# Handling of the post-norm scale at the layer boundary of the two-layer hybrid encoder (PSUM spread, SBUF copy, residual update)

A Trainium2 kernel in Tile, reviewed for correctness before it was run.

## The reference

~~~python
import math, functools
import jax, jax.numpy as jnp
from jax import lax
import numpy as np
D_MODEL = 1024
BATCH = 1
SEQ = 1024
DEPTH = 2
DEC_BATCH = 1
DEC_SEQ = 32
PAST_LEN = 1024
CHUNK = 64
HEAD_DIM = 64
A_WIDTH = 256
A_GROUPS = 4
A_GROUP_DIM = A_WIDTH // A_GROUPS
A_CHUNK = 128
B_HEADS = 8
B_KV_HEADS = 2
B_GROUP = B_HEADS // B_KV_HEADS
B_WIDTH = B_HEADS * HEAD_DIM
B_KV_WIDTH = B_KV_HEADS * HEAD_DIM
B_WINDOW = 128
B_PREV = B_WINDOW // CHUNK
C_HEADS = 4
C_WIDTH = C_HEADS * HEAD_DIM
C_PREV = 8
C_REACH = C_PREV * CHUNK
C_REL_CLIP = 128
T5_BUCKETS = 32
T5_MAX_DIST = 128
MIX_WIDTH = A_WIDTH + B_WIDTH + C_WIDTH
PROJ_SIZES = [A_WIDTH, A_WIDTH, A_WIDTH,
              B_WIDTH, B_KV_WIDTH, B_KV_WIDTH, B_WIDTH,
              C_WIDTH, C_WIDTH, C_WIDTH, C_WIDTH]
PROJ_SPLITS = [int(s) for s in np.cumsum(PROJ_SIZES)[:-1]]
IN_WIDTH = int(sum(PROJ_SIZES))
RMS_EPS = 1e-6
NEG_INF = -1e30
kernel_name = "hybrid_streaming_encoder_step"
def rmsnorm(x, g):
    x32 = x.astype(jnp.float32)
    y = x32 * lax.rsqrt(jnp.mean(x32 * x32, axis=-1, keepdims=True) + RMS_EPS)
    return (y * g.astype(jnp.float32)).astype(x.dtype)
def t5_bucket(rel):
    half = T5_BUCKETS // 2
    max_exact = half // 2
    ret = jnp.where(rel > 0, half, 0)
    n = jnp.abs(rel)
    nf = jnp.maximum(n, 1).astype(jnp.float32)
    large = max_exact + (jnp.log(nf / max_exact) / math.log(T5_MAX_DIST / max_exact)
                         * (half - max_exact)).astype(jnp.int32)
    large = jnp.minimum(large, half - 1)
    return ret + jnp.where(n < max_exact, n, large)
def t5_bias_block(table, rel):
    b = table[t5_bucket(rel)].astype(jnp.float32)
    tq, l = rel.shape
    return jnp.transpose(b, (2, 0, 1)).reshape(B_KV_HEADS, B_GROUP, tq, l)
def c_bias_block(table, rel):
    idx = jnp.clip(rel, -C_REL_CLIP, C_REL_CLIP) + C_REL_CLIP
    b = table[idx].astype(jnp.float32)
    return jnp.transpose(b, (2, 0, 1))[:, None]
def band_rel(tq, length, n_past):
    return jnp.arange(length)[None, :] - n_past - jnp.arange(tq)[:, None]
def band_gather(x, n_prev):
    s = x.shape[1]
    n = s // CHUNK
    xp = jnp.pad(x, ((0, 0), (n_prev * CHUNK, 0), (0, 0), (0, 0)))
    idx = jnp.arange(n)[:, None] * CHUNK + jnp.arange((n_prev + 1) * CHUNK)[None, :]
    return xp[:, idx]
def band_valid(n, n_prev):
    length = (n_prev + 1) * CHUNK
    return (jnp.arange(n)[:, None] * CHUNK - n_prev * CHUNK + jnp.arange(length)[None, :]) >= 0
def block_attention(q, k, v, bias, valid, sinks):
    s = jnp.einsum('bnqhgd,bnlhd->bnhgql', q, k).astype(jnp.float32) * (HEAD_DIM ** -0.5) + bias
    if valid is not None:
        s = jnp.where(valid[None, :, None, None, None, :], s, NEG_INF)
    if sinks is None:
        p = jax.nn.softmax(s, axis=-1)
    else:
        sink = sinks.astype(jnp.float32).reshape(bias.shape[0], bias.shape[1], 1, 1)
        m = jnp.maximum(jnp.max(s, axis=-1, keepdims=True), sink)
        e = jnp.exp(s - m)
        p = e / (jnp.sum(e, axis=-1, keepdims=True) + jnp.exp(sink - m))
    return jnp.einsum('bnhgql,bnlhd->bnqhgd', p.astype(v.dtype), v)
def band_attention_prompt(q, k, v, n_prev, kv_heads, bias_fn, sinks, keep):
    bn, s, _ = q.shape
    n = s // CHUNK
    group = q.shape[-1] // (kv_heads * HEAD_DIM)
    qb = q.reshape(bn, n, CHUNK, kv_heads, group, HEAD_DIM)
    kh = k.reshape(bn, s, kv_heads, HEAD_DIM)
    vh = v.reshape(bn, s, kv_heads, HEAD_DIM)
    length = (n_prev + 1) * CHUNK
    bias = bias_fn(band_rel(CHUNK, length, n_prev * CHUNK))
    o = block_attention(qb, band_gather(kh, n_prev), band_gather(vh, n_prev),
                        bias, band_valid(n, n_prev), sinks)
    keep = min(keep, s)
    return o.reshape(bn, s, -1), kh[:, s - keep:], vh[:, s - keep:]
def band_attention_sample(q, k, v, cache_k, cache_v, kv_heads, bias_fn, sinks):
    bn, t, _ = q.shape
    group = q.shape[-1] // (kv_heads * HEAD_DIM)
    qb = q.reshape(bn, 1, t, kv_heads, group, HEAD_DIM)
    kn = k.reshape(bn, t, kv_heads, HEAD_DIM)
    vn = v.reshape(bn, t, kv_heads, HEAD_DIM)
    kk = jnp.concatenate([cache_k.astype(kn.dtype), kn], axis=1)[:, None]
    vv = jnp.concatenate([cache_v.astype(vn.dtype), vn], axis=1)[:, None]
    lc = cache_k.shape[1]
    bias = bias_fn(band_rel(t, lc + t, lc))
    o = block_attention(qb, kk, vv, bias, None, sinks)
    return o.reshape(bn, t, -1), kn, vn
def mixer_a(au, av, az, g_v, ws, bs, chunk_len):
    bn, s, _ = au.shape
    n = s // chunk_len
    vn = rmsnorm(av, g_v)
    shp = (bn, n, chunk_len, A_GROUPS, A_GROUP_DIM)
    w = jnp.tril(ws[:, :chunk_len, :chunk_len])
    mix = (jnp.einsum('gts,bnsgd->bntgd', w, vn.reshape(shp))
           + jnp.transpose(bs[:, :chunk_len])[None, None, :, :, None])
    y = (au.reshape(shp) * mix).reshape(bn, s, A_WIDTH)
    return y * jax.nn.silu(az), vn
def mixer_inputs(x, g_pre, w_in):
    h = rmsnorm(x, g_pre)
    return jnp.split(h @ w_in, PROJ_SPLITS, axis=-1)
def mixer_output(x, ya, yb, yc, w_out, g_post):
    y = jnp.concatenate([ya, yb, yc], axis=-1) @ w_out
    return x + rmsnorm(y, g_post)
def setup_inputs(seed: int = 0) -> dict:
    key = jax.random.key(seed)
    ks = jax.random.split(key, 18)
    b_keep = min(B_WINDOW, PAST_LEN)
    c_keep = min(C_REACH, PAST_LEN)
    nrm = jax.random.normal
    f32 = jnp.float32
    return {
        "x_prompt": nrm(ks[0], (BATCH, SEQ, D_MODEL), f32),
        "x_sample": nrm(ks[1], (DEC_BATCH, DEC_SEQ, D_MODEL), f32),
        "cache_b_k": nrm(ks[2], (DEPTH, DEC_BATCH, b_keep, B_KV_HEADS, HEAD_DIM), f32),
        "cache_b_v": nrm(ks[3], (DEPTH, DEC_BATCH, b_keep, B_KV_HEADS, HEAD_DIM), f32),
        "cache_c_k": nrm(ks[4], (DEPTH, DEC_BATCH, c_keep, C_HEADS, HEAD_DIM), f32),
        "cache_c_v": nrm(ks[5], (DEPTH, DEC_BATCH, c_keep, C_HEADS, HEAD_DIM), f32),
        "g_pre": 1.0 + 0.05 * nrm(ks[6], (DEPTH, D_MODEL), f32),
        "g_post": 1.0 + 0.05 * nrm(ks[7], (DEPTH, D_MODEL), f32),
        "w_in": nrm(ks[8], (DEPTH, D_MODEL, IN_WIDTH), f32) * D_MODEL ** -0.5,
        "w_out": nrm(ks[9], (DEPTH, MIX_WIDTH, D_MODEL), f32) * MIX_WIDTH ** -0.5,
        "a_norm_g": 1.0 + 0.05 * nrm(ks[10], (DEPTH, A_WIDTH), f32),
        "a_ws": nrm(ks[11], (DEPTH, A_GROUPS, A_CHUNK, A_CHUNK), f32) * A_CHUNK ** -0.5,
        "a_bs": 1.0 + 0.05 * nrm(ks[12], (DEPTH, A_GROUPS, A_CHUNK), f32),
        "b_sinks": nrm(ks[13], (DEPTH, B_HEADS), f32),
        "c_rel_bias": 0.1 * nrm(ks[14], (DEPTH, 2 * C_REL_CLIP + 1, C_HEADS), f32),
        "t5_bias": 0.1 * nrm(ks[15], (T5_BUCKETS, B_HEADS), f32),
    }
def reference(x_prompt, x_sample, cache_b_k, cache_b_v, cache_c_k, cache_c_v,
              g_pre, g_post, w_in, w_out, a_norm_g, a_ws, a_bs, b_sinks,
              c_rel_bias, t5_bias):
    t5_fn = functools.partial(t5_bias_block, t5_bias)
    xp, xs = x_prompt, x_sample
    bkp, bvp, ckp, cvp = [], [], [], []
    bks, bvs, cks, cvs, avs = [], [], [], [], []
    for l in range(DEPTH):
        c_fn = functools.partial(c_bias_block, c_rel_bias[l])
        au, av, az, bq, bk, bv, bz, cq, ck, cv, cz = mixer_inputs(xp, g_pre[l], w_in[l])
        ya, _ = mixer_a(au, av, az, a_norm_g[l], a_ws[l], a_bs[l], A_CHUNK)
        yb, kb, vb = band_attention_prompt(bq, bk, bv, B_PREV, B_KV_HEADS, t5_fn, b_sinks[l], B_WINDOW)
        yc, kc, vc = band_attention_prompt(cq, ck, cv, C_PREV, C_HEADS, c_fn, None, C_REACH)
        xp = mixer_output(xp, ya, yb * jax.nn.silu(bz), yc * jax.nn.silu(cz), w_out[l], g_post[l])
        bkp.append(kb); bvp.append(vb); ckp.append(kc); cvp.append(vc)
        au, av, az, bq, bk, bv, bz, cq, ck, cv, cz = mixer_inputs(xs, g_pre[l], w_in[l])
        ya, va = mixer_a(au, av, az, a_norm_g[l], a_ws[l], a_bs[l], xs.shape[1])
        yb, kb, vb = band_attention_sample(bq, bk, bv, cache_b_k[l], cache_b_v[l], B_KV_HEADS, t5_fn, b_sinks[l])
        yc, kc, vc = band_attention_sample(cq, ck, cv, cache_c_k[l], cache_c_v[l], C_HEADS, c_fn, None)
        xs = mixer_output(xs, ya, yb * jax.nn.silu(bz), yc * jax.nn.silu(cz), w_out[l], g_post[l])
        bks.append(kb); bvs.append(vb); cks.append(kc); cvs.append(vc); avs.append(va)
    return (xp, xs,
            jnp.stack(bkp), jnp.stack(bvp), jnp.stack(ckp), jnp.stack(cvp),
            jnp.stack(bks), jnp.stack(bvs), jnp.stack(cks), jnp.stack(cvs), jnp.stack(avs))
_drawn_inputs = setup_inputs
def setup_inputs(seed=0):
    import zlib
    import numpy as np
    out = dict(_drawn_inputs(seed))
    spreads = {}
    factors = {'b_sinks': 8.0, 'c_rel_bias': 7.789, 't5_bias': 3.957}
    for name, (base, spread) in spreads.items():
        noise = np.random.default_rng([zlib.crc32(name.encode()), seed]).standard_normal(out[name].shape)
        drawn = base * np.exp(spread * noise) if base else spread * noise
        out[name] = __import__('jax').numpy.asarray(drawn.astype(out[name].dtype))
    for name, factor in factors.items():
        out[name] = (out[name] * factor).astype(out[name].dtype)
    return out
~~~

## The kernel before

This version deadlocked:

~~~text
DeadlockException: Deadlock detected!
Tile pspt_1280_6618 (needed by I-6619, InstMatmult from kernel.py::256) is waiting for a slot of tag 'pt' of pool 'pp' (bufs=1); all of that tag's slots are held by pspt_1256_6461.
If the tiles on a line above must be live at the same time, raise bufs= for their tag or give some of them another tag.
  line 909, in kernel: with tile.TileContext(nc) as tc:
~~~

~~~python
from collections import deque
from contextlib import ExitStack
import concourse.bass as bass
import concourse.tile as tile
from concourse import mybir
from concourse._compat import with_exitstack
from concourse.masks import make_identity
F32 = mybir.dt.float32
F32R = mybir.dt.float32r
AF = mybir.ActivationFunctionType
ALU = mybir.AluOpType
PSUM = bass.MemoryType.PSUM
L = 2
D = 1024
SEQ = 1024
NS = 32
NT = SEQ + NS
KB = 8
TOK = ((0, 384), (384, 384), (768, 288))
EPS = 1e-6
NEG = -1e30
BIG = 3e38
BLOCKS = (
    ["bk", "bv"] + [f"bq{i}" for i in range(4)] + ["av0", "av1", "ck0", "cv0", "cq0"]
    + ["bz0", "bz1", "ck1", "cv1", "cq1", "au0", "au1", "az0", "az1", "bz2", "bz3", "cz0", "cz1"]
)
BIDX = {n: i for i, n in enumerate(BLOCKS)}
NB_Q = {"b": 0, "c": 4, "a": 6}
FB_W = 383
FC_W = 767
T5_STARTS = (8, 12, 16, 23, 32, 46, 64, 91)
RATIO = 0.6
@with_exitstack
def encoder(
    ctx: ExitStack,
    tc: tile.TileContext,
    xT: bass.AP,
    w: bass.AP,
    wo: bass.AP,
    gs: bass.AP,
    cbk: bass.AP,
    cbv: bass.AP,
    cck: bass.AP,
    ccv: bass.AP,
    aws: bass.AP,
    abias: bass.AP,
    ag: bass.AP,
    sinks: bass.AP,
    crel: bass.AP,
    t5: bass.AP,
    onehot: bass.AP,
    o_y: bass.AP,
    o_bk: bass.AP,
    o_bv: bass.AP,
    o_ck: bass.AP,
    o_cv: bass.AP,
    o_av: bass.AP,
):
    nc = tc.nc
    pe, act, dve, pool, dma = nc.tensor, nc.scalar, nc.vector, nc.gpsimd, nc.sync
    ctx.enter_context(tc.manual_schedule())
    cp = ctx.enter_context(tc.tile_pool(name="cp", bufs=1))
    wp = ctx.enter_context(tc.tile_pool(name="wp", bufs=1))
    pp = ctx.enter_context(tc.tile_pool(name="pp", bufs=1, space=PSUM))
    dr = ctx.enter_context(tc.tile_pool(name="dr", bufs=1, space=bass.MemoryType.DRAM))
    uid = [0]
    def tl(shape, tag, bufs, dt=F32):
        uid[0] += 1
        return wp.tile(shape, dt, tag=tag, name=f"{tag}_{uid[0]}", bufs=bufs)
    def ps(shape, tag, bufs):
        uid[0] += 1
        return pp.tile(shape, F32, tag=tag, name=f"ps{tag}_{uid[0]}", bufs=bufs)
    def tmp():
        return tl([128, 384], "tmp", 5)
    def ps_d():
        return ps([128, 384], "d", 2)
    def ps_s():
        return ps([128, 1024], "S", 2)
    def ps_t():
        return ps([128, 512], "pt", 1)
    def ps_v():
        return ps([128, 512], "pv", 1)
    hh = [cp.tile([128, KB, T], F32R, name=f"hh{t}") for t, (_, T) in enumerate(TOK)]
    hl = [cp.tile([128, KB, T], F32R, name=f"hl{t}") for t, (_, T) in enumerate(TOK)]
    Y = cp.tile([128, KB, NT], F32, name="Y")
    R = cp.tile([128, NT], F32, name="R")
    ident = cp.tile([128, 128], F32, name="ident")
    ones = cp.tile([128, 1], F32, name="ones")
    mhalf = cp.tile([128, 4], F32, name="mhalf")
    g_sb = cp.tile([128, L, 2, KB], F32, name="g_sb")
    wt = cp.tile([128, 4, 128], F32, name="wt")
    bsb = cp.tile([128, 2, 128], F32, name="bsb")
    gab = cp.tile([128, 256], F32, name="gab")
    sinkb = cp.tile([128, 8], F32, name="sinkb")
    nsink = cp.tile([128, 8], F32, name="nsink")
    sk4 = cp.tile([128, 4, 2, 2], F32, name="sk4")
    ssk = cp.tile([128, 4], F32, name="ssk")
    fb_d = dr.tile([8, FB_W], F32, name="fb_d")
    fc_d = [dr.tile([4, FC_W], F32, name=f"fc_d{l}") for l in range(L)]
    x1_d = [dr.tile([128, KB, NT], F32, name=f"x1_d{l}") for l in range(L - 1)]
    entries = []
    for l in range(L):
        entries.append(("w", l, "bk", (0, 1)))
        entries.append(("w", l, "bv", (0, 1, 2)))
        entries.append(("w", l, "bk", (2,)))
        for n in BLOCKS[2:]:
            entries.append(("w", l, n, (0, 1, 2)))
        for t in range(3):
            for d in range(8):
                entries.append(("o", l, d if t % 2 == 0 else 7 - d, (t,)))
    NH = 2 * len(entries)
    raw, whi, wlo = {}, {}, {}
    def load_half(h):
        if h >= NH or h in raw:
            return
        kind, l, n, _ = entries[h // 2]
        src = w[l, BIDX[n]] if kind == "w" else wo[l, n]
        raw[h] = tl([128, 4, 128], "wraw", 3)
        a = 4 * (h % 2)
        dma.dma_start(raw[h], src[:, a : a + 4, :])
    def split_half(h):
        if h >= NH or h in whi:
            return
        load_half(h)
        r = raw[h]
        whi[h] = tl([128, 4, 128], "whi", 3, F32R)
        wlo[h] = tl([128, 4, 128], "wlo", 3, F32R)
        act.activation(whi[h], r, AF.Copy)
        dve.tensor_tensor(wlo[h], r, whi[h].bitcast(F32), ALU.subtract)
        load_half(h + 3)
    queue = deque()
    urgent = deque()
    done = set()
    credit = [0.0]
    def put(cost, fn, needs=(), marker=None):
        queue.append((cost, needs, fn, marker))
    def step():
        cost, needs, fn, marker = queue.popleft()
        assert all(n in done for n in needs), (needs,)
        fn()
        if marker:
            done.add(marker)
        return cost
    def pump(ns):
        credit[0] += ns
        while queue and all(n in done for n in queue[0][1]):
            if credit[0] < queue[0][0] * 0.5:
                break
            credit[0] -= step()
        credit[0] = min(credit[0], 2000.0)
    def drain_to(markers):
        while not all(m in done for m in markers):
            step()
    def rms_r(sq, scale):
        st = ps_v()
        for c in range(3):
            pe.matmul(st[:, c : c + 1], sq[:, 128 * c : 128 * c + 128], ones, start=True, stop=True)
        r = tl([128, 4], "r", 3)
        dve.tensor_scalar(r[:, 0:3], st[:, 0:3], scale, EPS, op0=ALU.mult, op1=ALU.add)
        pool.tensor_tensor(r[:, 0:3], r[:, 0:3], mhalf[:, 0:3], ALU.pow)
        return r
    def spread(r, t):
        T = TOK[t][1]
        rb = ps_t()
        for c in range(3):
            n = min(128, T - 128 * c)
            pe.matmul(rb[:, 128 * c : 128 * c + n], r[:, c : c + 1].to_broadcast([128, 128]),
                      ident[:, :n], start=True, stop=True)
        return rb
    def sq_tile(t):
        sq = tl([128, 384], "sq", 2)
        if TOK[t][1] < 384:
            pool.memset(sq[:, TOK[t][1] :], 0.0)
        return sq
    def sq_add(sq, src, T, first, eng):
        if first:
            act.activation(sq[:, :T], src, AF.Square)
        else:
            s = tmp()
            act.activation(s[:, :T], src, AF.Square)
            eng.tensor_tensor(sq[:, :T], sq[:, :T], s[:, :T], ALU.add)
    def h_split(l, t, k):
        a, T = TOK[t]
        src = Y[:, k, a : a + T]
        g = g_sb[:, l, 0, k : k + 1]
        act.activation(hh[t][:, k, :], src, AF.Copy, scale=g)
        dve.scalar_tensor_tensor(hl[t][:, k, :], src, g, hh[t][:, k, :].bitcast(F32),
                                 op0=ALU.mult, op1=ALU.subtract)
    def pre_items(l, t, sq):
        a, T = TOK[t]
        box = {}
        def p3():
            box["r"] = rms_r(sq[0], 1.0 / D)
        def p4():
            rb = spread(box["r"], t)
            act.activation(R[:, a : a + T], rb[:, :T], AF.Copy)
        return p3, p4
    def dense_half(dst, e, t, half, rhs_h, rhs_l):
        T = TOK[t][1]
        h = 2 * e + half
        for kk in range(4):
            k = 4 * half + kk
            pairs = ((whi[h], rhs_h), (whi[h], rhs_l), (wlo[h], rhs_h))
            for i, (a, b) in enumerate(pairs):
                pe.matmul(dst[:, :T], a[:, kk, :], b[t][:, k, :],
                          start=(k == 0 and i == 0), stop=(k == 7 and i == 2))
    st = {}
    def evac(l, n, t, d):
        a, T = TOK[t]
        p = d[:, :T]
        r = R[:, a : a + T]
        br, ty = n[0], n[1]
        i = int(n[2]) if len(n) > 2 else 0
        if ty == "q":
            dve.scalar_tensor_tensor(Y[:, NB_Q[br] + i, a : a + T], p, 0.125, r, op0=ALU.mult, op1=ALU.mult)
        elif ty == "k":
            kt = st[f"kk{n}"]
            raw_k = tmp()
            dve.tensor_tensor(raw_k[:, :T], p, r, ALU.mult)
            P = min(T, SEQ - a)
            act.activation(kt[:, 0, a : a + P], raw_k[:, :P], AF.Copy)
            pool.tensor_tensor(kt[:, 1, a : a + P], raw_k[:, :P], kt[:, 0, a : a + P].bitcast(F32), ALU.subtract)
            if t == 2:
                dve.tensor_copy(st[f"ks{n}"], raw_k[:, 256:288])
            out, first = (o_bk[l], 896) if br == "b" else (o_ck[l, i], 512)
            lo = max(a, first)
            if lo < a + T:
                dma.dma_start(out[:, lo - first : a + T - first], raw_k[:, lo - a : T])
        elif ty == "v" and br != "a":
            v = tmp()
            dve.tensor_tensor(v[:, :T], p, r, ALU.mult)
            out, first = (o_bv[l], 896) if br == "b" else (o_cv[l, i], 512)
            lo = max(a, first)
            if lo < a + T:
                dma.dma_start(out[:, lo - first : a + T - first], v[:, lo - a : T])
            urgent.append(lambda: v_transpose(n, t, v))
        elif ty == "v":
            dve.tensor_tensor(Y[:, 6 + i, a : a + T], p, r, ALU.mult)
        elif ty == "u":
            u = tmp()
            dve.tensor_tensor(u[:, :T], p, r, ALU.mult)
            pool.tensor_tensor(Y[:, 6 + i, a : a + T], Y[:, 6 + i, a : a + T], u[:, :T], ALU.mult)
        else:
            z, th = tmp(), tmp()
            b = NB_Q[br] + i
            dve.scalar_tensor_tensor(z[:, :T], p, 0.5, r, op0=ALU.mult, op1=ALU.mult)
            act.activation(th[:, :T], z[:, :T], AF.Tanh)
            dve.scalar_tensor_tensor(z[:, :T], th[:, :T], 1.0, z[:, :T], op0=ALU.add, op1=ALU.mult)
            pool.tensor_tensor(Y[:, b, a : a + T], Y[:, b, a : a + T], z[:, :T], ALU.mult)
    def v_transpose(n, t, v):
        a, T = TOK[t]
        vt = st[f"vv{n}"]
        nt = min(T, SEQ - a) // 128
        pt = ps_t()
        for c in range(nt):
            pe.transpose(pt[:, 128 * c : 128 * c + 128], v[:, 128 * c : 128 * c + 128], ident)
        if t == 2:
            pe.transpose(pt[:NS, 256:384], v[:, 256:288], ident)
        t0 = a // 128
        src = pt[:, : 128 * nt].rearrange("p (c j d) -> p c j d", c=nt, j=2)
        hi = vt[:, t0 : t0 + nt, :, 0, :]
        act.activation(hi, src, AF.Copy)
        dve.tensor_tensor(vt[:, t0 : t0 + nt, :, 1, :], src, hi.bitcast(F32), ALU.subtract)
        if t == 2:
            act.activation(st[f"vs{n}"][:NS, :], pt[:NS, 256:384], AF.Copy)
    class Unit:
        def __init__(self, l, br, pair, qp):
            self.l, self.br, self.pair, self.qp = l, br, pair, qp
            self.t0 = 2 * qp
            W = 1 if br == "b" else 4
            self.W = W
            self.lo = [max(0, self.t0 + q - W) for q in (0, 1)]
            self.n = [self.t0 + q - self.lo[q] + 1 for q in (0, 1)]
            common = list(range(self.lo[1], self.t0 + 1))
            slots = [(k, k) for k in common]
            slots.append((self.lo[0] if self.lo[0] < self.lo[1] else None, self.t0 + 1))
            chunks = [slots[i : i + 2] for i in range(0, len(slots), 2)]
            self.groups = [(j, c, i == 0, i == len(chunks) - 1) for j in (0, 1) for i, c in enumerate(chunks)]
            self.k = "bk" if br == "b" else f"ck{pair}"
            self.v = "bv" if br == "b" else f"cv{pair}"
            self.blk = NB_Q[br] + pair
            self.s = {}
            self.pt = {}
        def Q(self):
            c = 256 * self.qp
            src = Y[:, self.blk, c : c + 256]
            self.qh = tl([128, 256], "qh", 2, F32R)
            self.ql = tl([128, 256], "ql", 2, F32R)
            act.activation(self.qh, src, AF.Copy)
            pool.tensor_tensor(self.ql, src, self.qh.bitcast(F32), ALU.subtract)
        def mm_s(self, dst, j, q, c0, c1):
            kt = st["kk" + self.k]
            lo = 128 * self.lo[q]
            sl = slice(64 * j, 64 * j + 64)
            qs = slice(128 * q, 128 * q + 128)
            yield lambda: pe.matmul(dst, self.qh[sl, qs], kt[sl, 0, lo + c0 : lo + c1], start=True, stop=False)
            yield lambda: pe.matmul(dst, self.qh[sl, qs], kt[sl, 1, lo + c0 : lo + c1], start=False, stop=False)
            yield lambda: pe.matmul(dst, self.ql[sl, qs], kt[sl, 0, lo + c0 : lo + c1], start=False, stop=True)
        def parts(self):
            if self.br == "b":
                return [lambda: self.S(((0, 0), (0, 1), (1, 0), (1, 1)))]
            return [lambda: self.S(((0, 0), (1, 0))), lambda: self.S(((0, 1), (1, 1)))]
        def S(self, blocks):
            B = self.br == "b"
            src = {}
            if B:
                s_ps = ps_s()
                for q in (0, 1):
                    n = 128 * self.n[q]
                    for j in (0, 1):
                        src[j, q] = s_ps[:, 512 * j + 256 * q : 512 * j + 256 * q + n]
                    for a, b in zip(self.mm_s(src[0, q], 0, q, 0, n), self.mm_s(src[1, q], 1, q, 0, n)):
                        a()
                        b()
                for j in (0, 1):
                    tile_s = tl([128, 640], "s", 6)
                    for q in (0, 1):
                        self.s[j, q] = tile_s[:, 256 * q : 256 * q + 128 * self.n[q]]
            else:
                q = blocks[0][1]
                n = 128 * self.n[q]
                pst = [ps_s(), ps_s()]
                for c0 in range(0, n, 512):
                    c1 = min(n, c0 + 512)
                    for a, b in zip(self.mm_s(pst[0][:, c0:c1], 0, q, c0, c1), self.mm_s(pst[1][:, c0:c1], 1, q, c0, c1)):
                        a()
                        b()
                for j in (0, 1):
                    src[j, q] = pst[j][:, :n]
                    self.s[j, q] = tl([128, 640], "s", 6)[:, :n]
            nb = len(blocks)
            nm = tl([128, 4], "nm", 3)
            sm = tl([128, 4], "sm", 3)
            for b, (j, q) in enumerate(blocks):
                n = 128 * self.n[q]
                bias = self.bias[j][:, n - 1 :: -1]
                init = nsink[:, self.pair + 4 * j : self.pair + 4 * j + 1] if B else BIG
                dve.tensor_tensor_reduce(self.s[j, q], src[j, q], bias, -1.0, init, ALU.add, ALU.min, nm[:, b : b + 1])
                act.activation(self.s[j, q], self.s[j, q], AF.Exp, bias=nm[:, b : b + 1], scale=-1.0,
                               accum_out=sm[:, b : b + 1])
            if B:
                sx = tl([128, 4], "sx", 2)
                dve.tensor_tensor(sx, nm, sk4[:, self.pair, :, :].rearrange("p j q -> p (j q)"), ALU.add)
                act.activation(sx, sx, AF.Exp)
                dve.tensor_tensor(sm, sm, sx, ALU.add)
            rd = tl([128, 4], "rd", 3)
            dve.reciprocal(rd[:, :nb], sm[:, :nb])
            for b, (j, q) in enumerate(blocks):
                pool.tensor_scalar(self.s[j, q], self.s[j, q], rd[:, b : b + 1], None, op0=ALU.mult)
        def T(self, g):
            j, slots, _, _ = g
            pt = ps_t()
            w_ = 0
            where = []
            for q0, q1 in slots:
                cols = []
                for q, kt in ((0, q0), (1, q1)):
                    if kt is None:
                        continue
                    c = 128 * (kt - self.lo[q])
                    pe.transpose(pt[:, w_ : w_ + 128], self.s[j, q][:, c : c + 128], ident)
                    cols.append((q, kt, w_))
                    w_ += 128
                where.append(cols)
            ph = tl([128, 512], "ph", 2, F32R)
            pl = tl([128, 512], "pl", 2, F32R)
            act.activation(ph[:, :w_], pt[:, :w_], AF.Copy)
            dve.tensor_tensor(pl[:, :w_], pt[:, :w_], ph[:, :w_].bitcast(F32), ALU.subtract)
            self.pt[id(g)] = (where, ph, pl)
        def PV(self, g):
            j, _, first, last = g
            where, ph, pl = self.pt.pop(id(g))
            if first:
                self.o = ps_v()
            vt = st["vv" + self.v]
            mms = []
            for cols in where:
                if len(cols) == 2 and cols[0][1] == cols[1][1]:
                    mms.append((cols[0][1], slice(0, 256), cols[0][2], 256))
                else:
                    for q, kt, c in cols:
                        mms.append((kt, slice(128 * q, 128 * q + 128), c, 128))
            tot = 2 * len(mms)
            i = 0
            for kt, dst, c, n in mms:
                lhs = vt[:, kt, j, :, :].rearrange("p a d -> p (a d)")
                for p in (ph, pl):
                    pe.matmul(self.o[:, dst], lhs, p[:, c : c + n], start=(first and i == 0), stop=(last and i == tot - 1))
                    i += 1
            if last:
                ot = tl([128, 256], "ot", 2)
                mine = slice(64 * j, 64 * j + 64)
                other = slice(64 - 64 * j, 128 - 64 * j)
                act.activation(ot[mine, :], self.o[other, :256], AF.Copy)
                c = 256 * self.qp
                dve.tensor_tensor(Y[mine, self.blk, c : c + 256], self.o[mine, :256], ot[mine, :], ALU.add)
    def hankel(src_d, width, h, p0, rows, cols):
        return bass.AP(tensor=src_d.tensor, offset=src_d.offset + h * width + p0, ap=[[1, rows], [1, cols]])
    def load_bias(l, br, pair):
        out = []
        if br == "b":
            b = tl([128, 640], "bias", 3)
            for i, h in enumerate((pair, pair + 4)):
                dma.dma_start(b[:, 256 * i : 256 * i + 256], hankel(fb_d, FB_W, h, 0, 128, 256))
                out.append(b[:, 256 * i : 256 * i + 256])
        else:
            for h in (2 * pair, 2 * pair + 1):
                b = tl([128, 640], "bias", 3)
                dma.dma_start(b, hankel(fc_d[l], FC_W, h, 0, 128, 640))
                out.append(b)
        K = 256 if br == "b" else 640
        for b in out:
            pool.memset(b[0:64, 0:64], NEG)
            pool.memset(b[64:128, K - 64 : K], NEG)
        return out
    def a_items(l):
        items = []
        for t in range(9):
            n = 128 if t < 8 else NS
            a = 128 * t
            box = {}
            def a1(t=t, n=n, a=a, box=box):
                pt = ps_t()
                for b in (0, 1):
                    pe.transpose(pt[:n, 128 * b : 128 * b + 128], Y[:, 6 + b, a : a + n], ident)
                v = tmp()
                ss = tl([128, 4], "r", 3)
                act.activation(v[:n, :256], pt[:n, :256], AF.Square, accum_out=ss[:n, 0:1])
                dve.tensor_scalar(ss[:n, 0:1], ss[:n, 0:1], 1.0 / 256, EPS, op0=ALU.mult, op1=ALU.add)
                act.activation(v[:n, :256], pt[:n, :256], AF.Copy)
                pool.tensor_tensor(ss[:n, 0:1], ss[:n, 0:1], mhalf[:n, 0:1], ALU.pow)
                dve.scalar_tensor_tensor(v[:n, :256], v[:n, :256], ss[:n, 0:1], gab[:n, :], op0=ALU.mult, op1=ALU.mult)
                if t == 8:
                    dma.dma_start(o_av[l], v[:NS, :256])
                box["v"] = v
            def a2(t=t, n=n, a=a, box=box):
                v = box["v"]
                pt = ps_t()
                for g in range(4):
                    b, half = g // 2, g % 2
                    pe.matmul(pt[64 * half : 64 * half + 64, 128 * b : 128 * b + n], v[:n, 64 * g : 64 * g + 64],
                              wt[:n, g, :n], start=True, stop=True)
                src = pt[:, :256].rearrange("p (b t) -> p b t", b=2)[:, :, :n]
                dve.tensor_tensor(Y[:, 6:8, a : a + n], src, bsb[:, :, :n], ALU.add)
            items.append((250, a1, ("av0.2", "av1.2"), None))
            items.append((870, a2, (), "A" if t == 8 else None))
        order = [items[0]]
        for t in range(1, 9):
            order += [items[2 * t], items[2 * t - 1]]
        order.append(items[17])
        return order
    def softmax_sample(s, src, bias, init, sink):
        nm = tl([128, 4], "nm", 3)
        sm = tl([128, 4], "sm", 3)
        dve.tensor_tensor_reduce(s, src, bias, -1.0, init, ALU.add, ALU.min, nm[:, 0:1])
        act.activation(s, s, AF.Exp, bias=nm[:, 0:1], scale=-1.0, accum_out=sm[:, 0:1])
        if sink is not None:
            sx = tl([128, 4], "sx", 2)
            act.activation(sx[:, 0:1], sink, AF.Exp, bias=nm[:, 0:1])
            dve.tensor_tensor(sm[:, 0:1], sm[:, 0:1], sx[:, 0:1], ALU.add)
        rd = tl([128, 4], "rd", 3)
        dve.reciprocal(rd[:, 0:1], sm[:, 0:1])
        pool.tensor_scalar(s, s, rd[:, 0:1], None, op0=ALU.mult)
    def sample_b_items(l):
        box = {}
        def load():
            m = tl([128, 640], "bias", 3)
            box["m"] = m
            dma.dma_start(m[:, 320:448], cbk[l])
            dma.dma_start(m[:, 448:576], cbv[l])
            for j in (0, 1):
                for g in range(4):
                    dma.dma_start(m[32 * g : 32 * g + 32, 160 * j : 160 * j + 160],
                                  hankel(fb_d, FB_W, 4 * j + g, 96, 32, 160))
            q = tl([128, 256], "ot", 2)
            box["q"] = q
            pool.tensor_copy(q[:, :128].rearrange("p (g t) -> p g t", g=4), Y[:, 0:4, SEQ:NT])
        def b1():
            m, q = box["m"], box["q"]
            sp = ps_s()
            for c, src in ((0, m[:, 320:448]), (128, st["ksbk"])):
                n = 128 if c == 0 else NS
                for j in (0, 1):
                    sl = slice(64 * j, 64 * j + 64)
                    pe.matmul(sp[:, 512 * j + c : 512 * j + c + n], q[sl, :128], src[sl, :], start=True, stop=True)
            s = tmp()
            box["s"] = s
            for j in (0, 1):
                softmax_sample(s[:, 160 * j : 160 * j + 160], sp[:, 512 * j : 512 * j + 160],
                               m[:, 160 * j + 159 : (160 * j - 1 if j else None) : -1], ssk[:, 2 + j : 3 + j], ssk[:, j : j + 1])
        def b2():
            s = box["s"]
            pt = ps_t()
            for j in (0, 1):
                pe.transpose(pt[:, 128 * j : 128 * j + 128], s[:, 160 * j : 160 * j + 128], ident)
                pe.transpose(pt[:NS, 256 + 128 * j : 384 + 128 * j], s[:, 160 * j + 128 : 160 * j + 160], ident)
            a, b = tmp(), tmp()
            act.activation(a[:, :256], pt[:, :256], AF.Copy)
            act.activation(b[:NS, :256], pt[:NS, 256:512], AF.Copy)
            box["p"] = a, b
        def b3():
            m = box["m"]
            a, b = box["p"]
            o = ps_v()
            for j in (0, 1):
                sl = slice(64 * j, 64 * j + 64)
                cs = slice(128 * j, 128 * j + 128)
                pe.matmul(o[sl, :128], m[:, 448 + 64 * j : 512 + 64 * j], a[:, cs], start=True, stop=False)
                pe.matmul(o[sl, :128], st["vsbv"][:NS, sl], b[:NS, cs], start=False, stop=True)
            act.activation(Y[:, 0:4, SEQ:NT], o[:, :128].rearrange("p (g t) -> p g t", g=4), AF.Copy)
        return [(0, load, ("bq3.2",), None), (0, lambda: None, (), None), (900, b1, (), None), (440, b2, (), None), (900, b3, (), "SB")]
    def sample_c_items(l):
        box = {}
        def load():
            m = tl([128, 2, 1024], "kk", 2)
            e = tl([128, 2048], "vv", 2)
            box["m"], box["e"] = m, e
            dma.dma_start(m[:, 0, :].rearrange("p (a b) -> p a b", a=2), cck[l])
            dma.dma_start(m[:, 1, :].rearrange("p (a b) -> p a b", a=4), ccv[l])
            for h in range(4):
                dma.dma_start(e[32 * h : 32 * h + 32, 0:544], hankel(fc_d[l], FC_W, h, 96, 32, 544))
            pool.memset(e[:, 640:896], 0.0)
            for p in (0, 1):
                for j in (0, 1):
                    sl = slice(64 * j, 64 * j + 64)
                    c = 640 + 128 * p + 32 * (2 * p + j)
                    pool.tensor_copy(e[sl, c : c + 32], Y[sl, 4 + p, SEQ:NT])
        def c1():
            m, e = box["m"], box["e"]
            sp = ps_s()
            for p in (0, 1):
                pe.matmul(sp[:, 0:512], e[:, 640 + 128 * p : 768 + 128 * p], m[:, 0, 512 * p : 512 * p + 512],
                          start=(p == 0), stop=(p == 1))
            for p in (0, 1):
                pe.matmul(sp[:, 512:544], e[:, 640 + 128 * p : 768 + 128 * p], st[f"ksck{p}"],
                          start=(p == 0), stop=(p == 1))
            s = e[:, 1024:1568]
            softmax_sample(s, sp[:, :544], e[:, 543::-1], BIG, None)
            box["s"] = s
        def c2():
            pt = ps_t()
            for c in range(4):
                pe.transpose(pt[:, 128 * c : 128 * c + 128], box["s"][:, 128 * c : 128 * c + 128], ident)
            act.activation(box["e"][:, 0:512], pt, AF.Copy)
        def c3():
            pt = ps_t()
            pe.transpose(pt[:NS, 0:128], box["s"][:, 512:544], ident)
            act.activation(box["e"][:NS, 512:640], pt[:NS, 0:128], AF.Copy)
        def c4():
            m, e = box["m"], box["e"]
            o = ps_v()
            for p in (0, 1):
                dst = o[:, 64 * p : 64 * p + 64]
                for c in range(4):
                    pe.matmul(dst, m[:, 1, 256 * c + 128 * p : 256 * c + 128 * p + 128],
                              e[:, 128 * c + 64 * p : 128 * c + 64 * p + 64], start=(c == 0), stop=False)
                pe.matmul(dst, st[f"vscv{p}"][:NS, :], e[:NS, 512 + 64 * p : 576 + 64 * p], start=False, stop=True)
            for j in (0, 1):
                sl = slice(64 * j, 64 * j + 64)
                act.activation(Y[sl, 4:6, SEQ:NT],
                               o[sl, :128].rearrange("p (a b t) -> p a b t", a=2, b=2)[:, :, j, :], AF.Copy)
        return [(0, load, ("cq1.2",), None), (0, lambda: None, (), None), (2100, c1, (), None), (440, c2, (), None),
                (110, c3, (), None), (2200, c4, (), "SC")]
    def attention(l):
        units = [Unit(l, "b", i, q) for i in range(4) for q in range(4)]
        units += [Unit(l, "c", i, q) for i in range(2) for q in range(4)]
        def with_bias(u):
            def f():
                key = (u.br, u.pair)
                if key not in st:
                    st[key] = load_bias(l, u.br, u.pair)
                u.bias = st[key]
                u.Q()
            return f
        for key in [k for k in st if isinstance(k, tuple)]:
            del st[key]
        def needs(u):
            q = f"bq{u.pair}" if u.br == "b" else f"cq{u.pair}"
            return (f"{u.k}.2", f"{u.v}.2", f"V{u.v}.2", f"{q}.2")
        sb, aa, sc = sample_b_items(l), a_items(l), sample_c_items(l)
        extra = {}
        g0 = 0
        for u in units:
            u.g0 = g0
            g0 += len(u.groups)
        bu, cu = units[:16], units[16:]
        for i, it in enumerate(sb):
            extra.setdefault(bu[5].g0 + i, []).append(it)
        for i, it in enumerate(aa):
            extra.setdefault(bu[9].g0 + (i * 14) // len(aa), []).append(it)
        at = cu[5].g0
        for i, it in enumerate(sc):
            extra.setdefault(at + i, []).append(it)
        put(0, with_bias(units[0]), needs(units[0]))
        for p in units[0].parts():
            put(1300, p)
        put(0, with_bias(units[1]), needs(units[1]))
        g = 0
        late = []
        prev = None
        for i, u in enumerate(units):
            nxt = units[i + 1] if i + 1 < len(units) else None
            parts = nxt.parts() if nxt else []
            ng = len(u.groups)
            at = {}
            for k, p in enumerate(parts):
                at.setdefault(k * ng // len(parts), []).append(p)
            cost_s = 0
            if nxt:
                cost_s = sum(nxt.n) * 128 * 6 / 2.4 / len(parts)
            for gi, grp in enumerate(u.groups):
                for p in at.get(gi, ()):
                    put(cost_s, p)
                if gi == ng - 1 and i + 2 < len(units):
                    put(0, with_bias(units[i + 2]), needs(units[i + 2]))
                put(107 * sum(sum(1 for x in s if x is not None) for s in grp[1]), lambda u=u, grp=grp: u.T(grp))
                if prev:
                    put(430, prev[0], (), prev[1])
                mark = None
                if gi == ng - 1 and u.qp == 3:
                    mark = f"{u.br}{u.pair}"
                prev = ((lambda u=u, grp=grp: u.PV(grp)), mark)
                late += extra.get(g, ())
                while late and (grp[2] or late[0][3] != "SC"):
                    it = late.pop(0)
                    put(*it[:2], needs=it[2], marker=it[3])
                g += 1
        put(430, prev[0], (), prev[1])
        for it in late:
            put(*it[:2], needs=it[2], marker=it[3])
    for k in range(2):
        dma.dma_start(Y[:, k, 0:384], xT[:, k, 0:384])
    dma.dma_start(g_sb, gs)
    load_half(0)
    for k in range(2, 8):
        dma.dma_start(Y[:, k, 0:384], xT[:, k, 0:384])
        if k == 3:
            load_half(1)
    make_identity(nc, ident)
    pool.memset(ones, 1.0)
    pool.memset(mhalf, -0.5)
    def layer_consts(l):
        dma.dma_start(wt, aws[l])
        for g in range(4):
            b, half = g // 2, g % 2
            dma.dma_start(bsb[64 * half : 64 * half + 64, b, :], abias[l, g : g + 1, :].to_broadcast([64, 128]))
        dma.dma_start(gab, ag[l : l + 1, :].to_broadcast([128, 256]))
        dma.dma_start(sinkb, sinks[l : l + 1, :].to_broadcast([128, 8]))
        for j in (0, 1):
            for g in range(4):
                dma.dma_start(ssk[32 * g : 32 * g + 32, j : j + 1], sinks[l : l + 1, 4 * j + g : 4 * j + g + 1].to_broadcast([32, 1]))
        for g in range(4):
            pool.affine_select(wt[:, g, :], wt[:, g, :], pattern=[[1, 128]], compare_op=ALU.is_ge, fill=0.0,
                               base=0, channel_multiplier=-1)
        pool.tensor_scalar(nsink, sinkb, -1.0, None, op0=ALU.mult)
        pool.tensor_scalar(ssk[:, 2:4], ssk[:, 0:2], -1.0, None, op0=ALU.mult)
        pool.tensor_copy(sk4, sinkb.rearrange("p (j i) -> p i j", j=2).unsqueeze(3).to_broadcast([128, 4, 2, 2]))
        c, e = tmp(), tmp()
        dma.dma_start(c[:4, 0:256], crel[l, :, 1:257])
        pool.tensor_copy(c[:4, 256:384], c[:4, 255:256].to_broadcast([4, 128]))
        pool.tensor_copy(e[:4, :], c[:4, 255:256].to_broadcast([4, 384]))
        dma.dma_start(fc_d[l][:, 0:384], c[:4, :])
        dma.dma_start(fc_d[l][:, 384:FC_W], e[:4, : FC_W - 384])
    def t5_table():
        oh = tl([32, 384], "tmp", 5)
        tb = tl([32, 8], "t5", 1)
        dma.dma_start(oh[:, :FB_W], onehot)
        dma.dma_start(tb, t5)
        pt = ps_t()
        pe.matmul(pt[:8, :FB_W], tb, oh[:, :FB_W], start=True, stop=True)
        f = tl([8, 384], "tmp", 5)
        act.activation(f[:8, :FB_W], pt[:8, :FB_W], AF.Copy)
        dma.dma_start(fb_d, f[:8, :FB_W])
    def x0_items(t):
        a, T = TOK[t]
        box = [None]
        def f(k):
            def g():
                if k == 0:
                    box[0] = sq_tile(t)
                h_split(0, t, k)
                sq_add(box[0], Y[:, k, a : a + T], T, k == 0, pool)
            return g
        return [f(k) for k in range(8)], box
    xs = [x0_items(t) for t in range(3)]
    split_half(0)
    for k in range(8):
        xs[0][0][k]()
        if k == 0:
            split_half(1)
    def x_load(t):
        a, T = TOK[t]
        def f():
            for k in range(8):
                dma.dma_start(Y[:, k, a : a + T], xT[:, k, a : a + T])
        return f
    x_load(1)()
    x_load(2)()
    p3, p4 = pre_items(0, 0, xs[0][1])
    for f in xs[1][0]:
        f()
    done.add("X0.0.0")
    done.add("X0.1.0")
    put(0, lambda: None, ("H0",))
    put(300, p3)
    put(0, t5_table)
    put(300, p4, (), "R0.0.0")
    p3, p4 = pre_items(0, 1, xs[1][1])
    put(300, p3)
    put(600, p4, (), "R0.1.0")
    put(0, lambda: layer_consts(0), (), "LC0")
    for k, f in enumerate(xs[2][0]):
        put(300, f, (), "X0.2.0" if k == 7 else None)
    p3, p4 = pre_items(0, 2, xs[2][1])
    put(1500, p3)
    put(1500, p4, (), "R0.2.0")
    def boundary(l, t, box):
        a, T = TOK[t]
        b = {}
        last = l == L - 1
        def p1():
            b["r"] = rms_r(box[0], 1.0 / D)
        def p2():
            b["rb"] = spread(b["r"], t)
        def xload(k):
            c = tl([128, 640], "s", 6)
            b[k] = c
            src = xT if l == 0 else x1_d[l - 1]
            dma.dma_start(c[:, :T], src[:, k, a : a + T])
        def x(k):
            def f():
                y = Y[:, k, a : a + T]
                dve.scalar_tensor_tensor(y, y, g_sb[:, l, 1, k : k + 1], b["rb"][:, :T], op0=ALU.mult, op1=ALU.mult)
                if k + 5 < 8:
                    xload(k + 5)
                pool.tensor_tensor(y, y, b[k][:, :T], ALU.add)
                if last:
                    dma.dma_start(o_y[:, k, a : a + T], y)
                    return
                dma.dma_start(x1_d[l][:, k, a : a + T], y)
                if k == 0:
                    b["sq"] = [sq_tile(t)]
                h_split(l + 1, t, k)
                sq_add(b["sq"][0], y, T, k == 0, dve)
            return f
        put(1000, lambda: [xload(k) for k in range(5)])
        put(1000, p1)
        put(2000, p2)
        for k in range(8):
            put(1500, x(k), (), f"X{l + 1}.{t}.0" if k == 7 else None)
        if not last:
            bb = [None]
            def p3():
                bb[0] = rms_r(b["sq"][0], 1.0 / D)
            def p4():
                rb = spread(bb[0], t)
                act.activation(R[:, a : a + T], rb[:, :T], AF.Copy)
            put(3000, p3)
            put(1500, p4, (), f"R{l + 1}.{t}.0")
    done.add("H")
    sqb = {}
    for e, (kind, l, n, toks) in enumerate(entries):
        split_half(2 * e)
        split_half(2 * e + 1)
        if kind == "w":
            if n == "bk" and toks[0] == 0:
                for nm_ in ("bk",):
                    st["kk" + nm_] = tl([128, 2, 1024], "kk", 2, F32R)
                    st["ks" + nm_] = tl([128, NS], "ks", 3)
            if n == "bv":
                st["vvbv"] = tl([128, 8, 2, 2, 64], "vv", 2, F32R)
                st["vsbv"] = tl([128, 128], "vs", 3)
            if n in ("ck0", "ck1"):
                if n == "ck1":
                    drain_to(["b3"])
                st["kk" + n] = tl([128, 2, 1024], "kk", 2, F32R)
                st["ks" + n] = tl([128, NS], "ks", 3)
            if n in ("cv0", "cv1"):
                st["vv" + n] = tl([128, 8, 2, 2, 64], "vv", 2, F32R)
                st["vs" + n] = tl([128, 128], "vs", 3)
            if n == "bq0":
                attention(l)
        for ti, t in enumerate(toks):
            T = TOK[t][1]
            if kind == "w":
                drain_to([f"X{l}.{t}.0"])
            d = ps_d()
            for half in (0, 1):
                dense_half(d, e, t, half, hh, hl)
                if ti == 0 and half == 0:
                    split_half(2 * e + 2)
                if ti == len(toks) - 1 and half == 0:
                    split_half(2 * e + 3)
                done.add("H0")
                while urgent:
                    urgent.popleft()()
                pump(12 * (T / 2.4 + 2.5) * (RATIO if kind == "w" and n not in ("bk", "bv") else 1.0))
            if kind == "w":
                req = [f"R{l}.{t}.0"]
                if n[1] == "z" and n[0] != "a":
                    req += [n[0] + n[2]] + ([f"S{n[0].upper()}"] if t == 2 else [])
                if n[:2] == "au":
                    req += ["A"]
                if n[:2] == "av" and l == 0:
                    req += ["LC0"]
                drain_to(req)
                evac(l, n, t, d)
                if n in ("bv", "cv0", "cv1"):
                    urgent.append(lambda n=n, t=t: done.add(f"V{n}.{t}"))
                done.add(f"{n}.{t}")
                if n == "cz1":
                    a = TOK[t][0]
                    for k in (6, 7, 0, 1, 2, 3, 4, 5) if False else range(8):
                        src = Y[:, k, a : a + T]
                        act.activation(hh[t][:, k, :], src, AF.Copy)
                        eng = dve if k % 2 else pool
                        eng.tensor_tensor(hl[t][:, k, :], src, hh[t][:, k, :].bitcast(F32), ALU.subtract)
            else:
                a = TOK[t][0]
                first = e == 0 or entries[e - 1][0] == "w" or entries[e - 1][3] != toks
                if first:
                    sqb[t] = [sq_tile(t)]
                    cnt = 0
                act.activation(Y[:, n, a : a + T], d[:, :T], AF.Copy)
                sq_add(sqb[t][0], Y[:, n, a : a + T], T, first, pool)
                cnt += 1
                if cnt == 8:
                    boundary(l, t, sqb[t])
                    if t == 0 and l + 1 < L:
                        for m in ("A", "SB", "SC", "b0", "b1", "b2", "b3", "c0", "c1", "LC0"):
                            done.discard(m)
                        for x in [x for x in done if "." in x]:
                            done.discard(x)
                        put(0, lambda l=l: layer_consts(l + 1), (), "LC0")
    while queue:
        step()
def _perm_in(np):
    cols = []
    base = {"au": 0, "av": 256, "az": 512, "bq": 768, "bk": 1280, "bv": 1408, "bz": 1536,
            "cq": 2048, "ck": 2304, "cv": 2560, "cz": 2816}
    for n in BLOCKS:
        b = base[n[:2]]
        if n[:2] in ("bq", "bz"):
            i = int(n[2])
            for h in (i, i + 4):
                cols += range(b + 64 * h, b + 64 * h + 64)
        else:
            i = int(n[2]) if len(n) > 2 else 0
            cols += range(b + 128 * i, b + 128 * i + 128)
    return np.array(cols)
def _perm_out(np):
    rows = []
    for i in range(4):
        for h in (i, i + 4):
            rows += range(256 + 64 * h, 256 + 64 * h + 64)
    rows += range(768, 1024)
    rows += range(0, 256)
    return np.array(rows)
def kernel(x_prompt, x_sample, cache_b_k, cache_b_v, cache_c_k, cache_c_v, g_pre, g_post, w_in, w_out,
           a_norm_g, a_ws, a_bs, b_sinks, c_rel_bias, t5_bias):
    import numpy as np
    import concourse.bacc as _bacc
    from concourse.bass_utils import run_bass_kernel_spmd as _run
    A = lambda v: np.ascontiguousarray(np.asarray(v))
    x = np.concatenate([np.asarray(x_prompt)[0], np.asarray(x_sample)[0]], axis=0)
    w = np.asarray(w_in)[:, :, _perm_in(np)].reshape(L, KB, 128, 24, 128)
    wo = np.asarray(w_out)[:, _perm_out(np), :].reshape(L, KB, 128, 8, 128)
    gs = np.stack([np.asarray(g_pre), np.asarray(g_post)], axis=1).reshape(L, 2, KB, 128)
    ck = np.asarray(cache_c_k)[:, 0].reshape(L, 512, 2, 128)
    cv = np.asarray(cache_c_v)[:, 0].reshape(L, 4, 128, 256)
    onehot = np.zeros((32, FB_W), np.float32)
    for i in range(FB_W):
        rel = 127 - i
        m = abs(rel)
        b = m if m < 8 else 7 + sum(m >= s for s in T5_STARTS)
        onehot[b + (16 if rel > 0 else 0), i] = 1.0
    arrays = {
        "xT": A(x.T.reshape(KB, 128, NT).transpose(1, 0, 2)),
        "w": A(w.transpose(0, 3, 2, 1, 4)),
        "wo": A(wo.transpose(0, 3, 2, 1, 4)),
        "gs": A(gs.transpose(3, 0, 1, 2)),
        "cbk": A(np.asarray(cache_b_k)[:, 0].reshape(L, 128, 128).transpose(0, 2, 1)),
        "cbv": A(np.asarray(cache_b_v)[:, 0].reshape(L, 128, 128)),
        "cck": A(ck.transpose(0, 3, 2, 1)),
        "ccv": A(cv.transpose(0, 2, 1, 3)),
        "aws": A(np.asarray(a_ws).transpose(0, 3, 1, 2)),
        "abias": A(a_bs),
        "ag": A(a_norm_g),
        "sinks": A(b_sinks),
        "crel": A(np.asarray(c_rel_bias)[:, ::-1].transpose(0, 2, 1)),
        "t5": A(t5_bias),
        "onehot": onehot,
    }
    outs = {
        "y": (128, KB, NT),
        "bk": (L, 128, 128 + NS),
        "bv": (L, 128, 128 + NS),
        "ck": (L, 2, 128, 512 + NS),
        "cv": (L, 2, 128, 512 + NS),
        "av": (L, NS, 256),
    }
    nc = _bacc.Bacc("TRN2", target_bir_lowering=False, num_devices=1)
    feeds, args = {}, []
    for n, a in arrays.items():
        feeds[f"in_{n}_dram"] = a
        args.append(nc.dram_tensor(f"in_{n}_dram", a.shape, F32, kind="ExternalInput").ap())
    for n, s in outs.items():
        args.append(nc.dram_tensor(f"out_{n}_dram", s, F32, kind="ExternalOutput").ap())
    with tile.TileContext(nc) as tc:
        encoder(tc, *args)
    r = _run(nc, [feeds], core_ids=[0])
    o = {n: np.asarray(r.results[0][f"out_{n}_dram"]) for n in outs}
    y = o["y"].transpose(2, 1, 0).reshape(NT, D)
    bk, bv = (o[n].transpose(0, 2, 1).reshape(L, 1, 128 + NS, 2, 64) for n in ("bk", "bv"))
    ck, cv = (o[n].transpose(0, 3, 1, 2).reshape(L, 1, 512 + NS, 4, 64) for n in ("ck", "cv"))
    return tuple(A(v) for v in (
        y[None, :SEQ], y[None, SEQ:],
        bk[:, :, :128], bv[:, :, :128], ck[:, :, :512], cv[:, :, :512],
        bk[:, :, 128:], bv[:, :, 128:], ck[:, :, 512:], cv[:, :, 512:],
        o["av"].reshape(L, 1, NS, 256),
    ))
~~~

## The change

After each output projection the kernel computes a per-token RMS factor, spreads it over all partitions with a small matmul into PSUM, and applies it with the post-norm gain and the residual, one 128-feature block at a time. These steps sit in a work queue that is interleaved with the dense matmuls of the next token tile or the next layer. This version copies the spread factor into the token slice of the SBUF tile `R` as soon as it is made, so that the single `pt` PSUM bank is released within the same queue step. The eight block updates then read `R`, and the next layer's pre-norm factor later takes its place there.

~~~diff
--- before.py
+++ after.py
@@ -720,18 +720,19 @@
         last = l == L - 1
         def p1():
             b["r"] = rms_r(box[0], 1.0 / D)
         def p2():
-            b["rb"] = spread(b["r"], t)
+            rb = spread(b["r"], t)
+            act.activation(R[:, a : a + T], rb[:, :T], AF.Copy)
         def xload(k):
             c = tl([128, 640], "s", 6)
             b[k] = c
             src = xT if l == 0 else x1_d[l - 1]
             dma.dma_start(c[:, :T], src[:, k, a : a + T])
         def x(k):
             def f():
                 y = Y[:, k, a : a + T]
-                dve.scalar_tensor_tensor(y, y, g_sb[:, l, 1, k : k + 1], b["rb"][:, :T], op0=ALU.mult, op1=ALU.mult)
+                dve.scalar_tensor_tensor(y, y, g_sb[:, l, 1, k : k + 1], R[:, a : a + T], op0=ALU.mult, op1=ALU.mult)
                 if k + 5 < 8:
                     xload(k + 5)
                 pool.tensor_tensor(y, y, b[k][:, :T], ALU.add)
                 if last:
~~~

## The check

The check is the build for the chip, then a run in the instruction-level simulator with its race detector on. The run must end, and the outputs must be finite and agree with the reference within bounds. The ways it can end:

A. it passes
B. a data race: two accesses to the same memory (SBUF, PSUM or DRAM) that nothing orders, a PSUM bank conflict among them
C. a semaphore race: a wait that different increments can meet, or an increment or clear that is not ordered with a wait and can change what the wait sees
D. deadlock or hang: instructions wait on each other for ever, whether the build finds the cycle, the simulator stops, or the run times out
E. NaN or inf turns up in an output or on the way
F. wrong values: finite, but they differ from the reference by more than the check allows
G. a read of memory that was never written or still holds another tile's data, or an access out of bounds
H. the build refuses the kernel: no space, an operand or instruction that the hardware rules do not allow, or a check of the builder such as low-precision accumulation
I. the chip stops the program with an error

## The review, before the run

**The `pt` bank.** `ps_t` has one slot. Before the change, `b["rb"]` lived from `p2` to `x(7)`. Layer 1's `bk`/`bv` stream runs while boundary (0,2) is still queued, so an urgent `v_transpose` asked for `pt` in between. Now `p2` ends with `act.activation(R[:, a : a + T], rb[:, :T], AF.Copy)`, the last access of `rb`. The other `ps_t` users (`p4`, `v_transpose`, `T`, `a1`, `a2`, `b2`, `c2`, `c3`, `t5_table`) also finish with the tile inside one step. No `pt` tile crosses a queue step any more.

**`R` used twice.** This place deserves the least trust.
- Layer l's readers of slice t are the `evac` calls. All precede the `"o"` entries, and `boundary(l, t)` is queued only after eight of those, so the old factor is dead.
- `p2` writes on ACT, `x(0..7)` read on DVE, and `p4` overwrites on ACT. This is FIFO order on one tile, so Tile tracks the RAW and WAR.
- Layer l+1's `evac` for t waits for `R{l+1}.t.0`, the marker of `p4`. No such read can fall between `p2` and `p4`. Stale markers are discarded when boundary (0,0) is queued.
- Slices 0–383, 384–767 and 768–1055 are disjoint. For t=2, `spread` fills 128+128+32 = 288 columns, exactly the columns copied.

**Other tags, past the point where the earlier build stopped.** Queue costs are unchanged, so the traced order is the same apart from the added copy.
- `pv` (1 slot): `rms_r` finishes with it inside its step. PV accumulations open only in attention, whose steps are queued as one block with no boundary step in between. `c4` is held back until `grp[2]`.
- `s` (6): five `xload`s plus one in `x(0)` make 6. The next load takes block 0's slot, freed by `x(0)`'s pool add. In c units the second S part comes after all j=0 transposes, so 4+2 suffice.
- `sq` (2): a 384-token output tile pumps 16×1950 = 31200 against a boundary cost of 20500 (16000 in the last layer). The old boundary's tile is therefore gone before `sqb[2]`.
- `tmp` (5): at most two held by A or the sample step, plus `z` and `th`, or plus one pending `v`.
- `kk`/`vv` (2): `drain_to(["b3"])` frees bk/bv before ck1/cv1. `m` and `e` come after pair 0's last unit. Layer 1 repeats layer 0.
- `whi`/`wlo` (3): a single-token entry holds 2e+1, 2e+2 and 2e+3 after its first half.

**PSUM.** Banks are 2 (`d`) + 4 (`S`) + 1 + 1 = 8. In PV the first matmul covers all 256 columns, so later `start=False` matmuls add to written data. The skill page "PSUM — Partial Sum Buffer" says a start flag clears the accumulate bits of the whole bank per written quadrant. The groups sharing a bank here run one after another or sit in different quadrants.

**Operands.** `scalar_tensor_tensor` now takes two SBUF tensors, `Y` and `R`, both starting at partition 0. The different-quadrant trouble in "VectorE: DVE Perf Modes" does not arise. The edit adds no tile; the tags sum to about 212,000 bytes per partition, under the about 208 KiB usable.

**Uninitialised data.** `sq_tile` zeroes columns 288–383 for t=2. The spread writes every column that is copied. `x1_d` slices are stored in layer 0 before layer 1 loads them.

**Numerics.** The formula stays y·g·r plus residual. A PSUM-to-SBUF fp32 copy of the same kind already serves the pre-norm factor.

What remains is that no simulator result is known for this interleaving: an unseen fault in attention or the DRAM Hankel reads would appear only now. Nothing in those paths depends on the edit.

A 82%, B 3%, C 1%, D 5%, E 1%, F 4%, G 2%, H 2%, I 0%.

Forecast: A

## The result

The version passed the check.

## Why

**What the earlier run decides.** The version before stopped at the build over the one `pt` slot. Counting the printed lines, kernel.py line 256 is the first `pe.transpose` in `v_transpose`, so the waiter is a V transpose. In that version `b["rb"]` was the only `pt` tile that outlived its queue step: made in `p2`, last read in `x(7)`.

The place follows by elimination.
- Layer 0's V entries run before any boundary exists.
- In layer 1 the `bk` entry drains `X` and `R` for token tiles 0 and 1, so boundaries (0,0) and (0,1) are done before `bv`.
- `bv` for t=2 drains `X1.2.0` before its urgent work.
- That leaves the transpose of `bv` t=0, popped in the first half of `bv` t=1, with boundary (0,2) open.

The numbers agree. Six pumps of 1950 precede it, and at most 2000 of credit carries in, 13700 in all. Up to and including `p2` the boundary costs 4000. Six updates cost 9000, which leaves 700, and `x(6)` needs 750.

So in code order: `p2` takes the slot, some `x(k)` read it, `v_transpose` asks for it, and the remaining `x(k)` still have to read it. The transpose waits for a release that stands after it.

**Why it now holds.** `act.activation(R[:, a : a + T], rb[:, :T], AF.Copy)` is the last access to `rb` and belongs to the same step as `spread`. Whatever urgent work comes next finds the slot released after that copy.

**Why `R` may carry both factors.** The last layer-l reads of slice t are in the `evac` calls, all before the output entries. `p2` writes the slice, `x(k)` reads it, `p4` overwrites it, in queue order on one tile. Layer l+1 reads it only after `drain_to(req)` with `R{l}.{t}.0` (there `l` is the reading layer), which `p4` sets. While (0,2) is open, the `bk`/`bv` reads of `R` lie below column 768.

**Slips that would break it (not run).**
- The copy moved into `x(0)`: the tile again crosses a step, and it holds only if no urgent transpose falls between.
- `rb[:, :384]` for t=2: `spread` fills only 288 columns, so columns this tile never wrote would be read, and `R` ends at column 1056.
- Layer l+1's `evac` without the `R` marker: it could use the post-norm factor as the pre-norm one, giving finite wrong values.
- A second `pt` slot: `d` 2, `S` 4, `pt` 1 and `pv` 1 already fill eight banks, so there is no ninth.

**What is not settled.** The error message does not name the holder's source line; it is inferred. The pass gives no error size, and no run isolates the values the copy delivers. The attention, sample and output paths are vouched for by this one pass as a whole.

## On a chip

The simulator pass leaves open the numerical margin on silicon: "ScalarE: Activation LUTs" reports a measured `exp` error of up to 165 ULP from its spline tables, and nothing shown says whether the simulator reproduces it. The code opens every PSUM accumulation with a start flag, so it does not lean on accumulate bits left by an earlier kernel. No run on a chip is shown.

## The review in hindsight

The forecast was right, and the step that decided it was the list of all `ps_t` users ending in "No `pt` tile crosses a queue step any more." That covers every caller, not just the one that had failed. Following `R` through `p2`, `x`, `p4` and the next `evac` then closed the main new hazard the edit could bring.

The account of the old deadlock was correct but not counted: "an urgent `v_transpose` asked for `pt` in between" could have been fixed to `bv` t=0 in layer 1 by line 256 and the pump costs.

One reason given is true but idle. "Stale markers are discarded when boundary (0,0) is queued" is not what protects `R`. The marker `f"R{l + 1}.{t}.0"` carries the layer number, so a layer-0 `R` marker could never satisfy a layer-1 wait for `R`.

## What to carry to other kernels

When a one-slot PSUM tile is made in one work-queue step and read in later ones, list every other user of its tag and ask whether any can be emitted in between. If one can, evacuate the tile in the step that made it, since more slots may not exist once the banks are counted. When the copy goes into an existing buffer, show that the old contents have had their last reader and that the next reader waits for the next writer, column range by column range.
